# A change to a kernel

A Trainium2 kernel in raw Bass. Each change is traced through the code before it is run; then its result is given, and at the end why.

## The inputs

From the reference program:

~~~python
D_MODEL = 1024
BATCH = 1
SEQ = 256
DEPTH = 2
POOL_GROUPS = 4
POOL_GROUP_DIM = 64
POOL_WINDOWS = (2, 4, 8, 16)
POOL_DIM = POOL_GROUPS * POOL_GROUP_DIM
ATT_HEADS = 8
HEAD_DIM = 64
ATT_DIM = ATT_HEADS * HEAD_DIM
MOBA_BLOCK = 256
MOBA_TOPK = 3
MOBA_Q_CHUNK = 64
ROPE_THETA = 10000.0
SGU_GROUPS = 4
SGU_GROUP_DIM = 64
SGU_DIM = SGU_GROUPS * SGU_GROUP_DIM
SGU_CHUNK = 128
CONV_DIM = 256
CONV_WIDTH = 31
N_BRANCH = 4
FF_DIM = -(-8 * D_MODEL // (3 * 256)) * 256
IN_DIM = POOL_DIM + 3 * ATT_DIM + 2 * SGU_DIM + 2 * CONV_DIM
EPS = 1e-6
NEG = -1e30
kernel_name = 'hybrid_pool_moba_sgu_conv_gated_block'
_drawn_inputs = setup_inputs
def setup_inputs(seed: int = 0) -> dict:
    key = jax.random.key(seed)
    ks = jax.random.split(key, 32)
    L, D = DEPTH, D_MODEL
    def nrm(k, shape, scale):
        return jax.random.normal(k, shape, jnp.float32) * scale
    x = nrm(ks[0], (BATCH, SEQ, D), 1.0)
    positions = (jax.random.randint(ks[1], (BATCH, 1), 0, 1024) + jnp.arange(SEQ)[None, :]).astype(jnp.int32)
    return {
        'x': x,
        'positions': positions,
        'norm_mix_g': 1.0 + nrm(ks[2], (L, D), 0.05),
        'w_in': nrm(ks[3], (L, D, IN_DIM), D ** -0.5),
        'w_gate': nrm(ks[4], (L, D, N_BRANCH * D), D ** -0.5),
        'b_gate': nrm(ks[5], (L, N_BRANCH * D), 0.1),
        'pool_w': nrm(ks[6], (L, POOL_GROUPS, POOL_GROUP_DIM, POOL_GROUP_DIM), POOL_GROUP_DIM ** -0.5),
        'pool_scale': 1.0 + nrm(ks[7], (L, POOL_DIM), 0.1),
        'sgu_norm_g': 1.0 + nrm(ks[8], (L, SGU_DIM), 0.05),
        'sgu_norm_b': nrm(ks[9], (L, SGU_DIM), 0.02),
        'sgu_w': nrm(ks[10], (L, SGU_GROUPS, SGU_CHUNK, SGU_CHUNK), SGU_CHUNK ** -0.5),
        'sgu_b': 1.0 + nrm(ks[11], (L, SGU_GROUPS, SGU_CHUNK), 0.1),
        'conv_w': nrm(ks[12], (L, CONV_WIDTH, CONV_DIM), CONV_WIDTH ** -0.5),
        'conv_b': nrm(ks[13], (L, CONV_DIM), 0.02),
        'conv_norm_g': 1.0 + nrm(ks[14], (L, CONV_DIM), 0.05),
        'conv_norm_b': nrm(ks[15], (L, CONV_DIM), 0.02),
        'w_proj_a': nrm(ks[16], (L, POOL_DIM, D), POOL_DIM ** -0.5),
        'w_proj_b': nrm(ks[17], (L, ATT_DIM, D), ATT_DIM ** -0.5),
        'w_proj_c': nrm(ks[18], (L, SGU_DIM, D), SGU_DIM ** -0.5),
        'w_proj_d': nrm(ks[19], (L, CONV_DIM, D), CONV_DIM ** -0.5),
        'w_o': nrm(ks[20], (L, D, D), D ** -0.5),
        'norm_ffn_g': 1.0 + nrm(ks[21], (L, D), 0.05),
        'w_ffn_in': nrm(ks[22], (L, D, 2 * FF_DIM), D ** -0.5),
        'w_ffn_out': nrm(ks[23], (L, FF_DIM, D), FF_DIM ** -0.5),
        'final_norm_g': 1.0 + nrm(ks[24], (D,), 0.05),
    }
def setup_inputs(seed=0):
    import zlib
    import numpy as np
    out = dict(_drawn_inputs(seed))
    spreads = {}
    factors = {'sgu_norm_g': 3.877,
     'sgu_norm_b': 8.0,
     'conv_b': 3.351,
     'conv_norm_b': 6.914,
     'conv_norm_g': 3.013}
    for name, (base, spread) in spreads.items():
        noise = np.random.default_rng([zlib.crc32(name.encode()), seed]).standard_normal(out[name].shape)
        drawn = base * np.exp(spread * noise) if base else spread * noise
        out[name] = __import__('jax').numpy.asarray(drawn.astype(out[name].dtype))
    for name, factor in factors.items():
        out[name] = (out[name] * factor).astype(out[name].dtype)
    return out
~~~

## The kernel

This version passes the check below. Parts that the changes do not touch are left out, as marked.

~~~python
from contextlib import ExitStack
import numpy as np
import concourse.bass as bass
from concourse import mybir
ALU = mybir.AluOpType
ACT = mybir.ActivationFunctionType
AX = mybir.AxisListType
F32 = mybir.dt.float32
F32R = mybir.dt.float32r
BF16 = mybir.dt.bfloat16
I32 = mybir.dt.int32
P = 128
EPS = 1e-6
NEG = -1e30
WINDOWS = (2, 4, 8, 16)
HEAD_DIM = 64
# ... lines 17 to 23 left out
U_GATE = N_IN
GATE_BRANCH = (0, 2, 1, 3)
U_PROJ_A = U_GATE + 12
U_PROJ_C = U_PROJ_A + 1
U_PROJ_B = U_PROJ_A + 2
U_PROJ_D = U_PROJ_A + 4
U_GATE_D = U_PROJ_A + 5
# ... lines 31 to 40 left out
def gate_of(u):
    if U_GATE <= u < U_PROJ_A:
        i, dp = divmod(u - U_GATE, 4)
        return GATE_BRANCH[i], dp
# ... lines 45 to 47 left out
BANKS = {b: [f"unit{u}" for u in range(U_PROJ_A) if u % 4 == b] + ["A", "B", f"unit{U_GATE_D + b}"] for b in range(4)}
BANKS[2] += ["stat2"]
BANKS[3] += ["R2"]
# ... lines 51 to 60 stand in the diff
ROWS = {"b_gate": (0, 32), "pool_scale": (32, 2), "conv_b": (34, 2), "conv_norm_g": (36, 2),
        "conv_norm_b": (38, 2), "conv_w": (40, 62)}
N_ROWS = 102
DVE_CHAIN_PER_LAYER = 80
POOL_CHAIN_PER_LAYER = 8
PRE_DVE_ROPE = 10
PRE_DVE_OUT = PRE_DVE_ROPE + 14
def build(nc, T, out, inv_freq, inv_count):
    L, D, IN_DIM = T["w_in"].shape
    S = T["x"].shape[1]
    FF = T["w_ffn_out"].shape[1]
    KT = D // P
    TT = S // P
    CW = T["conv_w"].shape[1]
# ... lines 75 to 77 left out
    with ExitStack() as ctx:
        def sb(name, shape, dt=F32):
            return ctx.enter_context(nc.sbuf_tensor(name, shape, dt))
        def sem(name):
            return ctx.enter_context(nc.semaphore(name))
# ... lines 83 to 89 left out
        gates = sb("gates", [P, 4 * KT, S])
        qk = sb("qk", [P, 8, S])
        rot = sb("rot", [P, 2, S])
        v_sb = sb("v_sb", [P, TT, 512])
        y_hi = sb("y_hi", [P, 10, S], F32R)
# ... lines 95 to 102 left out
        sin_r = sb("sin_r", [P, 1, S])
        def part(owner, a, shape):
            flat = owner.rearrange("p k s -> p (k s)") if len(owner.shape) == 3 else owner
# ... lines 106 to 111 stand in the diff
        conv_n = part(sq[:, :, :], 12 * P, [TT, 256])
        E = PAD + S
        g_b = gates[:, KT:2 * KT, :]
        s2, s4 = part(g_b, 0, [2, E]), part(g_b, 2 * E, [2, E])
        s8, s16 = part(g_b, 4 * E, [E]), part(g_b, E, [E])
        conv_p = gates[:, 2 * KT - 2:2 * KT, :]
        g_d = gates[:, 3 * KT:4 * KT, :]
        zv, zu = g_d[:, 0:2, :], g_d[:, 2:4, :]
        yc_f, ya_f, pooled = g_d[:, 4:6, :], g_d[:, 0:2, :], g_d[:, 6:8, :]
        mtmp = part(qk[:, :, :], 0, [2, 2 * S])
        ff_g, ff_u, ff_a = (qk[:, 2 * i:2 * i + 2, :] for i in range(3))
        rows = sb("rows", [N_ROWS, P])
        gain_rows = sb("gain_rows", [2 * L * KT, P])
        gains = sb("gains", [P, 2 * L * KT])
        par = sb("par", [P, N_ROWS])
# ... lines 127 to 129 left out
        sgu_bias = sb("sgu_bias", [P, 2, P])
        pool_w = sb("pool_w", [P, 2, P])
        ws_nat = sb("ws_nat", [P, 4, P])
# ... lines 133 to 141 stand in the diff
        ifreq = sb("ifreq", [P, 1])
        st = sb("st", [P, 16])
        ist = sb("ist", [P, 4], I32)
        rms_t = sb("rms_t", [P, TT])
        diag = sb("diag", [P, TT, P])
        bn6 = sb("bn6", [P, TT, 6])
        mv = sb("mv", [P, TT, 2])
# ... lines 149 to 151 left out
        rden = sb("rden", [P, 4])
        ssq = sb("ssq", [P, 4])
# ... lines 154 to 159 stand in the diff
        bank_free = [sem(f"bank_free{b}") for b in range(8)]
        x_ready = sem("x_ready")
# ... lines 162 to 170 left out
        gate_ready = sem("gate_ready")
# ... lines 172 to 175 left out
        silu_done = sem("silu_done")
        ffa_ready = sem("ffa_ready")
# ... lines 178 to 184 stand in the diff
        vn_ready = sem("vn_ready")
        f_done = sem("f_done")
# ... lines 187 to 202 left out
        merged_ready = sem("merged_ready")
# ... lines 204 to 217 left out
        pre_const = sem("pre_const")
        pre_x0 = sem("pre_x0")
        pre_dve = sem("pre_dve")
        pre_act = sem("pre_act")
        pre_pe = sem("pre_pe")
        out_done = sem("out_done")
        def free_at(l, b, what, after=False):
            return l * len(BANKS[b]) + (BANKS[b].index(what) + (2 if after else 1))
# ... lines 226 to 229 left out
        def low(b):
            return bank[b][:, :].rearrange("p (f s) -> p f s", f=2)
        x_nat = gates[:, 0:8, :].rearrange("p k s -> p (k s)").rearrange("p (t d) -> p t d", t=TT)
        g_fin = gates[:, 8:12, :].rearrange("p k s -> p (k s)")
        o_nat = gates[:, 16:24, :].rearrange("p k s -> p (k s)").rearrange("p (t d) -> p t d", t=TT)
        pos_i = gates[:, 8, :].bitcast(I32)
        junk = gates[:, 24:32, :].rearrange("p k s -> p (k s)").rearrange("p (h n) -> p h n", h=4)
        block = ctx.enter_context(nc.Block())
        @block.sync
        def _(sp):
            for i in range(4):
                cs = slice(i * 2 * P, (i + 1) * 2 * P)
                sp.dma_start(x_nat[:, :, cs], T["x"][0].rearrange("(t p) d -> p t d", p=P)[:, :, cs])\
                    .then_inc(x_in[i], 16)
            def load(l, slot, use, src, n=UC):
                sp.wait_ge(lo_ready[slot], l * USES + use + 1)
# ... lines 246 to 251 stand in the diff
                return T["w_ffn_out"][l].rearrange("(j k p) n -> j p k n", p=P, k=2)[r0]
            def ffn_load(l, kind, j, slot, use):
# ... lines 254 to 257 left out
                else:
                    load(l, slot, use, down(l, j), n=D)
# ... lines 260 to 265 stand in the diff
                        branch, dp = gate_of(u)
                        load(l, slot, use, cols(T["w_gate"], l, branch * D + dp * UC))
                    elif u in (U_PROJ_A, U_PROJ_C, U_PROJ_D):
                        w = T["w_proj_" + {U_PROJ_A: "a", U_PROJ_C: "c", U_PROJ_D: "d"}[u]]
                        load(l, slot, use, w[l].rearrange("(k p) n -> p k n", p=P), n=D)
                    elif u < U_WO:
                        load(l, slot, use, T["w_proj_b"][l].rearrange("(j k p) n -> j p k n", p=P, k=2)[u - U_PROJ_B],
                             n=D)
# ... lines 274 to 277 left out
                with sp.Fori(0, FF_ITERS) as it:
# ... lines 279 to 284 left out
                    j = J_TAIL + c // 3 - (kind == "O") if u < UNITS - 1 else FF_STEPS - 1
                    ffn_load(l, kind, j, u % RING, u // RING)
# ... lines 287 to 296 stand in the diff
            pool.wait_ge(pre_const, 1)
# ... lines 298 to 304 stand in the diff
            nc.gpsimd.memset(pool_w[:, :, :], 0.0)
# ... lines 306 to 322 stand in the diff
            def link(l, ins):
                n[0] += 1
                ins.then_inc(pool_chain, 1)
                pool.wait_ge(pool_chain, l * POOL_CHAIN_PER_LAYER + n[0])
            def conv_taps2(l, w0, w1):
                for w in range(w0, w1):
                    c = ROWS["conv_w"][0] + 2 * w + 1
                    src = conv_h[:, 1, 32 - (CW - 1) + w:32 - (CW - 1) + w + S]
                    if w == 0:
                        ins = nc.gpsimd.tensor_tensor(conv_a[:, 1, :], src, par[:, c:c + 1].to_broadcast([P, S]),
                                                      ALU.mult)
                    else:
# ... lines 335 to 339 left out
                        ins = nc.gpsimd.tensor_tensor(conv_a[:, 1, :], conv_a[:, 1, :], tmp, ALU.add)
                    ins.then_inc(conv_tap2, 1)
            with pool.Fori(0, L) as l:
                pool.wait_ge(params_free, l + 1)
                for name, (r0, k) in ROWS.items():
                    src = T[name][l]
                    if name == "conv_w":
                        src = src.rearrange("w (c p) -> (w c) p", p=P)
                    else:
                        src = src.rearrange("(r p) -> r p", p=P)
                    pool.dma_start(rows[r0:r0 + k, :], src).then_inc(rows_in, 16)
# ... lines 351 to 353 left out
                for g in range(4):
                    half = slice(64 * (g % 2), 64 * (g % 2) + 64)
                    pool.dma_start(sgu_bias[half, g // 2, :], T["sgu_b"][l, g].partition_broadcast(64))\
                        .then_inc(mats_in, 16)
                    pool.dma_start(pool_w[half, g // 2, half], T["pool_w"][l, g]).then_inc(mats_in, 16)
                pool.wait_ge(mats_in, l * (16 * 11) + 16 * 11)
                pool.sem_inc(mats_seen, 1)
                nc.gpsimd.affine_select(out=ws_nat[:, :, :], in_=ws_nat[:, :, :], compare_op=ALU.is_ge, fill=0.0,
                                        base=0, pattern=[[0, 4], [-1, P]], channel_multiplier=1).then_inc(tri_ready, 1)
                pool.wait_ge(bank_free[2], free_at(l, 2, "unit6", True))
# ... lines 364 to 370 left out
                for g, total in enumerate((s2[:, 0], s4[:, 0], s8, s16)):
                    half = slice(64 * (g % 2), 64 * (g % 2) + 64)
# ... lines 373 to 381 left out
                for i in range(8):
                    dp = i % 4
# ... lines 384 to 389 left out
        def _(act):
# ... lines 391 to 399 left out
            def copy(o, i):
                return nc.scalar.activation(o, i, ACT.Copy)
# ... lines 402 to 405 left out
            def xg_hi(l, n, i):
                act.wait_ge(x_ready, l * 8 + (4 * n + i + 1))
                for f in range(2):
                    k = 2 * i + f
                    last = nc.scalar.activation(act_hi[:, k, :], x_res[:, k, :], ACT.Copy,
                                                scale=gains[:, bass.ds(l * KT + (n * L * KT + k), 1)])
                last.then_inc(act_hi_ready, 1)
# ... lines 413 to 416 left out
            def rms_copy(l, n):
                b, what = (6, "R1") if n == 0 else (3, "R2")
                act.wait_ge(rms_done, l * 2 + (n + 1))
                copy(rms_b[:, 0, :], bank[b][:, 0:S]).then_inc(bank_free[b], 1)
            def unit_done(l, u):
                act.wait_ge(w_used[u % RING], l * USES + (u // RING + 2))
            def evac(l, u):
                b = u % 4
                if u < 4:
                    unit_done(l, u)
                    copy(qk[:, 2 * u:2 * u + 2, :], low(b)).then_inc(bank_free[b], 1)
                elif u in (4, 7, 8):
                    unit_done(l, u)
                    act.wait_ge(diag_ready, l * 2 + 1)
                    for t in range(TT):
                        if u == 4:
                            last = nc.scalar.activation(zv[:, t, :], low(b)[:, t, :], ACT.Gelu_apprx_tanh,
                                                        scale=rms_t[:, t:t + 1])
# ... lines 435 to 438 left out
                elif u == 5:
                    act.wait_ge(bank_free[b], free_at(l, b, "unit5", True))
                    nc.scalar.activation(glu_t[:, :, :], glu_t[:, :, :], ACT.Tanh, scale=0.5).then_inc(glu_ready, 1)
                elif u == 9:
                    act.wait_ge(bank_free[b], free_at(l, b, "unit9", True))
                    nc.scalar.activation(zu, zu, ACT.Gelu_apprx_tanh).then_inc(gelu_done, 1)
                elif gate_of(u):
                    branch, dp = gate_of(u)
                    act.wait_ge(bank_free[b], free_at(l, b, f"unit{u}", True))
                    for f in range(2):
                        k = branch * KT + 2 * dp + f
                        last = nc.scalar.activation(gates[:, k, :], gates[:, k, :], ACT.Tanh, scale=0.5,
# ... lines 451 to 458 stand in the diff
                if u == 0:
                    act.wait_ge(par_done, l + 1)
                    copy(par[:, :], bank[6][:, 0:N_ROWS])
                    r0, k = ROWS["b_gate"]
                    nc.scalar.activation(half_bg[:, :], bank[6][:, r0:r0 + k], ACT.Copy, scale=0.5)\
                        .then_inc(bank_free[6], 1)
                    act.wait_ge(bank_free[6], free_at(l, 6, "par", True))
                if u == 2:
                    rms_copy(l, 0)
                if u == 7:
                    act.wait_ge(wst_done, l + 1)
                    copy(wsT[:, :, :], bank[6][:, :].rearrange("p (g s) -> p g s", g=4)).then_inc(bank_free[6], 1)
# ... lines 471 to 479 left out
                if u - 1 in ATT:
                    hp = ATT.index(u - 1)
                    act.wait_ge(rden_ready, l * HP + hp + 1)
                    for i in range(2):
                        for q, (a, b) in enumerate(((0, P), (P, 3 * P))):
                            c = 2 * q + i
                            last = nc.scalar.activation(probs[:, i, a:b], probs[:, i, a:b], ACT.Copy,
                                                        scale=rden[:, c:c + 1])
                    last.then_inc(probs_ready, 1)
                if u - 2 in ATT:
                    hp = ATT.index(u - 2)
                    for i in range(2):
                        act.wait_ge(pt_done, l * 2 * HP + 2 * hp + i + 1)
                        copy(probsT[:, i, :], bank[6 + i][:, 0:3 * P]).then_inc(bank_free[6 + i], 1)
                if u - 3 in ATT:
                    hp = ATT.index(u - 3)
                    act.wait_ge(pv_done, l * HP + hp + 1)
                    copy(y_hi[:, 2 + hp, :], bank[6][:, 0:S]).then_inc(yhi_ready, 1)
                if u == 14:
                    act.wait_ge(yc_ready, l + 1)
                    copy(y_hi[:, 6:8, :], yc_f).then_inc(yhi_ready, 1)
                if u == 16:
                    act.wait_ge(pool_done, l + 1)
                    for f in range(2):
                        c = ROWS["pool_scale"][0] + f
                        last = nc.scalar.activation(ya_f[:, f, :], bank[7][:, f * S:(f + 1) * S], ACT.Copy,
                                                    scale=par[:, c:c + 1])
# ... lines 507 to 509 left out
                if u == 20:
                    act.wait_ge(ct2_done, l + 1)
                    for f in range(2):
                        cg, cb = ROWS["conv_norm_g"][0] + f, ROWS["conv_norm_b"][0] + f
                        last = nc.scalar.activation(yd_f[:, f, :], bank[5][:, f * S:(f + 1) * S], ACT.Identity,
                                                    scale=par[:, cg:cg + 1], bias=par[:, cb:cb + 1])
# ... lines 516 to 527 left out
            def ffn_hi(l, even, j):
                act.wait_ge(ffa_ready, l * FF_STEPS + (j + 1))
                copy(ff_hi[:, 0 if even else 1, :, :], ff_a).then_inc(ffhi_ready, 1)
            act.wait_ge(pre_pe, 1)
            copy(gains[:, :], bank[0][:, 0:2 * L * KT]).then_inc(pre_act, 1)
            act.wait_ge(pre_act, 1)
            with act.Fori(0, L) as l:
# ... lines 535 to 539 left out
                act.wait_ge(pre_dve, PRE_DVE_ROPE)
# ... lines 541 to 564 left out
                        ffn_unit(l, U_LOOP, it * 2 + U_LOOP // RING, it, c)
                for c in range(5):
                    ffn_unit(l, U_TAIL, U_TAIL // RING, FF_ITERS, c)
# ... lines 568 to 573 stand in the diff
                nc.tensor.matmul(o, whi, ahi, start=first, stop=False, skip_group_check=skip)
                nc.tensor.matmul(o, whi, alo, start=False, stop=False, skip_group_check=skip)
                return nc.tensor.matmul(o, wlo, ahi, start=False, stop=last, skip_group_check=skip)
            def weights(l, slot, use):
                pe.wait_ge(lo_ready[slot], l * USES + use + 2)
            def bank_wait(l, b, what):
                pe.wait_ge(bank_free[b], free_at(l, b, what))
            def unit(l, slot, b, a_hi=act_hi, a_lo=act_lo):
# ... lines 582 to 588 left out
            def unit_early(l, slot, b, ready, a_hi=act_hi, a_lo=act_lo):
                hi, lo = kview(w_hi[slot]), kview(w_lo[slot])
                for i in range(KT // 2):
                    pe.wait_ge(act_lo_ready, ready + (i + 1))
# ... lines 593 to 608 left out
            def unit_rows(slot, b0, hi_in, lo_in, first, last_k, done=None, order=range(4), free=None):
                hi, lo = wide(w_hi[slot]), wide(w_lo[slot])
                for nth, dp in enumerate(order):
                    if free is not None:
                        bank_wait(free[0], b0 + dp, free[1])
# ... lines 614 to 621 left out
            def norm_stat(l, n):
                b, what = (7, "stat1") if n == 0 else (2, "stat2")
                bank_wait(l, b, what)
# ... lines 625 to 629 left out
            def norm_rms(l, n):
                b, what = (6, "R1") if n == 0 else (3, "R2")
                bank_wait(l, b, what)
                pe.wait_ge(diag_ready, l * 2 + (n + 1))
                for t in range(TT):
                    last = nc.tensor.matmul(bank[b][:, t * P:t * P + P], ones[:, :], diag[:, t, :], start=True, stop=True)
                last.then_inc(rms_done, 1)
            def misc(l, u):
                if u == 0:
                    pe.wait_ge(rows_in, l * (16 * len(ROWS)) + 16 * len(ROWS))
                    bank_wait(l, 6, "par")
                    nc.tensor.transpose(bank[6][:, 0:N_ROWS], rows[:, :], ident[0:N_ROWS, 0:N_ROWS])\
                        .then_inc(par_done, 1)
                if u == 1:
# ... lines 644 to 656 stand in the diff
                    for g in range(4):
                        last = nc.tensor.transpose(bank[6][:, g * P:(g + 1) * P], ws_nat[:, g, :], ident[:, :])
                    last.then_inc(wst_done, 1)
                if u in ATT:
                    hp = ATT.index(u)
                    if hp == 0:
                        pe.wait_ge(rope_ready, l * 4 + 4)
                    for i in range(2):
# ... lines 665 to 671 stand in the diff
                        nc.tensor.matmul(s_bank[:, P:3 * P], qk[h, hp, P:2 * P], qk[h, 4 + hp, :],
                                         start=False, stop=True, skip_group_check=True).then_inc(s_done, 1)
                if u - 2 in ATT:
                    hp = ATT.index(u - 2)
                    pe.wait_ge(probs_ready, l * HP + hp + 1)
                    for i in range(2):
                        bank_wait(l, 6 + i, f"PT{hp}")
                        for c in range(3):
                            last = nc.tensor.transpose(bank[6 + i][:, c * P:(c + 1) * P], probs[:, i, c * P:(c + 1) * P],
                                                       ident[:, :])
                        last.then_inc(pt_done, 1)
                if u == 13:
                    bank_wait(l, 7, "F")
                    pe.wait_ge(vn_ready, l + 1)
                    pe.wait_ge(bank_free[6], free_at(l, 6, "wsT", True))
                    for g in range(4):
                        for t in range(TT):
                            c0 = (g // 2) * S + t * P
# ... lines 690 to 692 left out
                if u - 3 in ATT:
                    hp = ATT.index(u - 3)
                    for i in range(2):
                        pe.wait_ge(bank_free[6 + i], free_at(l, 6 + i, f"PT{hp}", True))
                        o = bank[6][64 * i:64 * i + 64, :]
                        c0 = (2 * hp + i) * HEAD_DIM
# ... lines 699 to 703 left out
                if u == 16:
                    bank_wait(l, 7, "pool")
# ... lines 706 to 710 left out
                if u == 17:
                    bank_wait(l, 5, "cT1")
# ... lines 713 to 737 left out
            def proj(l, u):
                which, k0, b0, ready = {U_PROJ_A: ("A", 0, 0, 1), U_PROJ_C: ("C", 6, 4, 1), U_PROJ_B: ("B", 2, 0, 2),
                                        U_PROJ_B + 1: ("B", 4, 0, 2), U_PROJ_D: ("D", 8, 4, 3)}[u]
                pe.wait_ge(ylo_ready, l * 3 + ready)
                first, complete = u != U_PROJ_B + 1, u != U_PROJ_B
                unit_rows(u % RING, b0, [y_hi[:, k0 + k, :] for k in range(2)], [y_lo[:, k0 + k, :] for k in range(2)],
                          first, complete, done=pj_done if complete and which != "D" else None,
                          order=ORDER_A if which == "A" else range(4), free=(l, which) if first else None)
            pe.wait_ge(pre_const, 3)
            pe.wait_ge(gain_in, 16 * 2)
            nc.tensor.transpose(bank[0][:, 0:2 * L * KT], gain_rows[:, :], ident[0:2 * L * KT, 0:2 * L * KT])\
                .then_inc(pre_pe, 1)
# ... lines 750 to 757 left out
            pe.wait_ge(pre_act, 1)
            pe.wait_ge(pre_const, 5)
            with pe.Fori(0, L) as l:
                for u in range(U_WO):
                    weights(l, u % RING, u // RING)
                    if u < U_PROJ_A or u >= U_GATE_D:
                        bank_wait(l, u % 4, f"unit{u}")
# ... lines 765 to 773 left out
                for i in range(4):
                    u = U_WO + i
                    weights(l, u % RING, u // RING)
                    pe.wait_ge(bank_free[i], free_at(l, i, f"unit{U_GATE_D + i}", True))
                    if i == 0:
                        unit_early(l, u % RING, i, l * 12 + 4, y_hi, y_lo)
                    else:
                        unit(l, u % RING, i, y_hi, y_lo)
# ... lines 782 to 784 left out
                norm_stat(l, 1)
                ffn_in(l, (U_FFN + 1) % RING, (U_FFN + 1) // RING, 1, 0)
# ... lines 787 to 793 stand in the diff
                        b = 0 if h else 2
                        uses = [use0 + ((c + 3 * h + i) // RING - c // RING) for i in range(3)]
# ... lines 796 to 803 left out
            for n, h in enumerate((0, 2, 1, 3)):
# ... lines 805 to 810 left out
                last.then_inc(pre_pe, 1)
        @block.vector
        def _(dve):
            for s in range(RING):
                dve.sem_inc(lo_ready[s], 1)
            dve.sem_inc(params_free, 1)
# ... lines 817 to 819 left out
            def link(l, ins):
                if l is None:
                    pre[0] += 1
                    ins.then_inc(pre_dve, 1)
                    dve.wait_ge(pre_dve, pre[0])
                else:
                    n[0] += 1
                    ins.then_inc(dve_chain, 1)
# ... lines 828 to 859 left out
            def square_sum(l, n, i):
                dve.wait_ge(sq_done, l * 8 + (4 * n + i + 1))
                link(l, V.tensor_tensor(sq[:, 0:2, :], sq[:, 0:2, :], sq[:, 2 * i:2 * i + 2, :], ALU.add))
                if i == 3:
                    V.tensor_tensor(sq[:, 0, :], sq[:, 0, :], sq[:, 1, :], ALU.add).then_inc(ssum_ready, 1)
            def norm_scale(l, n):
                b, what = (7, "stat1") if n == 0 else (2, "stat2")
                dve.wait_ge(stat_done, l * 2 + (n + 1))
                V.tensor_scalar(st[:, 0:2], bank[b][:, 0:2], 1.0 / D, EPS, ALU.mult, ALU.add).then_inc(bank_free[b], 1)
                dve.wait_ge(bank_free[b], free_at(l, b, what, True))
# ... lines 870 to 877 left out
            def lo_of(o_lo, src, o_hi, count, l):
                dve.wait_ge(yhi_ready, l * 7 + count)
                return V.tensor_tensor(o_lo, src, o_hi.bitcast(F32), ALU.subtract)
            def conv_taps(l, w0, w1):
                for w in range(w0, w1):
                    c = ROWS["conv_w"][0] + 2 * w
                    src = conv_h[:, 0, 32 - (CW - 1) + w:32 - (CW - 1) + w + S]
                    if w == 0:
                        cb = ROWS["conv_b"][0]
                        ins = V.tensor_scalar(conv_a[:, 0, :], src, par[:, c:c + 1], par[:, cb:cb + 1],
                                              ALU.mult, ALU.add)
                    else:
                        dve.wait_ge(conv_tap, l * CW + w)
                        ins = V.scalar_tensor_tensor(conv_a[:, 0, :], src, par[:, c:c + 1], conv_a[:, 0, :],
                                                     ALU.mult, ALU.add)
                    ins.then_inc(conv_tap, 1)
            def misc(l, u):
                if 3 <= u <= 6:
                    i = u - 3
                    if i == 0:
                        dve.wait_ge(bank_free[6], free_at(l, 6, "R1", True))
# ... lines 899 to 913 stand in the diff
                    scaled(glu_t[:, :, :], 1, l).then_inc(bank_free[1], 1)
                if u == 6:
                    dve.wait_ge(glu_ready, l + 1)
                    link(l, V.tensor_scalar(glu_t[:, :, :], glu_t[:, :, :], 0.5, 0.5, ALU.mult, ALU.add))
                    link(l, V.tensor_tensor(glu_t[:, :, :], glu_t[:, :, :], rms_b[:, :, :].to_broadcast([P, 2, S]),
                                            ALU.mult))
                    unit_done(l, 6)
                    V.tensor_tensor(conv_h[:, :, 32:32 + S], glu_t[:, :, :], low(2), ALU.mult)\
                        .then_inc(bank_free[2], 1)
                    dve.wait_ge(bank_free[2], free_at(l, 2, "unit6", True))
# ... lines 924 to 929 left out
                if gate_of(u):
                    branch, dp = gate_of(u)
                    k = branch * KT + 2 * dp
                    unit_done(l, u)
                    scaled(gates[:, k:k + 2, :], u % 4, l).then_inc(bank_free[u % 4], 1)
                if u == 8:
                    dve.wait_ge(bank_free[0], free_at(l, 0, "unit4", True))
# ... lines 937 to 948 left out
                    V.tensor_tensor(zv[:, :, :], zv[:, :, :],
                                    ln_b[:, :].unsqueeze(1).to_broadcast([P, TT, 256]), ALU.add).then_inc(vn_ready, 1)
# ... lines 951 to 973 left out
                if u - 3 in ATT:
                    hp = ATT.index(u - 3)
                    count = (1, 3, 5, 6)[hp]
# ... lines 977 to 1000 left out
                if u == 21:
                    dve.wait_ge(swish_ready, l + 1)
                    link(l, V.tensor_scalar(swish_t[:, :, :], swish_t[:, :, :], 0.5, 0.5, ALU.mult, ALU.add))
                    V.tensor_tensor(yd_f[:, :, :], yd_f[:, :, :], swish_t[:, :, :], ALU.mult).then_inc(yd_ready, 1)
                if u == 23:
                    lo_of(y_lo[:, 8:10, :], yd_f[:, :, :], y_hi[:, 8:10, :], 7, l).then_inc(ylo_ready, 1)
# ... lines 1007 to 1009 left out
            def gated(which, dp, b, o):
                k = {"A": 0, "B": 1, "C": 2, "D": 3}[which] * KT + 2 * dp
                return V.scalar_tensor_tensor(o, gates[:, k:k + 2, :], 1.0, low(b), ALU.add, ALU.mult)
            def merge(l, u):
                if u in (U_PROJ_A, U_PROJ_C, U_PROJ_B + 1):
                    nth, which, b0 = {U_PROJ_A: (0, "A", 0), U_PROJ_C: (1, "C", 4), U_PROJ_B + 1: (2, "B", 0)}[u]
                    if which == "A":
                        dve.wait_ge(gate_ready, l * 16 + 12)
                    for i, dp in enumerate(ORDER_A if which == "A" else range(4)):
# ... lines 1019 to 1022 left out
                        b, m = b0 + dp, gates[:, 2 * dp:2 * dp + 2, :]
                        tmp = mtmp[:, dp % 2, :].rearrange("p (f s) -> p f s", f=2)
                        if which == "A":
                            gated(which, dp, b, m).then_inc(bank_free[b], 1)
                        else:
                            i = 4 * (nth - 1) + dp
                            if i >= 1:
                                dve.wait_ge(madd_done, l * 8 + i)
# ... lines 1031 to 1049 stand in the diff
                    x_update(l, 1, i)
                    if i >= 1:
                        xg_lo(l, 1, i - 1)
                    if i >= 2:
                        square_sum(l, 1, i - 1)
# ... lines 1055 to 1060 stand in the diff
                                y_hi[:, 2 * i:2 * i + 2, :].bitcast(F32), ALU.subtract).then_inc(act_lo_ready, 1)
            def ffn_gate(l, slot, use, even, j):
                b = 0 if even else 2
# ... lines 1064 to 1067 left out
            def ffn_up(l, slot, use, even, j, it):
# ... lines 1069 to 1073 left out
                dve.wait_ge(bank_free[b], l * len(BANKS[b]) + (it + (FFN_FROM[b] + (3 if even else 2))))
                dve.wait_ge(silu_done, l * FF_STEPS + (1 if j is None else j + 1))
                V.tensor_tensor(ff_a, ff_g, ff_u, ALU.mult).then_inc(ffa_ready, 1)
# ... lines 1077 to 1105 left out
            with dve.Fori(0, L) as l:
# ... lines 1107 to 1126 left out
                dve.wait_ge(bank_free[3], free_at(l, 3, "R2", True))
# ... lines 1128 to 1146 left out
                ffn_lo(l, True, FF_STEPS - 1)
            assert n[0] == DVE_CHAIN_PER_LAYER, n[0]
            for i in range(4):
# ... lines 1150 to 1167 stand in the diff
def kernel(**inputs):
    import numpy as _np
# ... lines 1170 to 1174 left out
    for name in _INS:
        a = _np.ascontiguousarray(inputs[name])
        arrays[f"in_{name}"] = a
        T[name] = nc.dram_tensor(f"in_{name}", a.shape, _mybir.dt.from_np(a.dtype), kind="ExternalInput").ap()
    S = inputs["x"].shape[1]
# ... lines 1180 to 1186 stand in the diff
    aps = {}
    for name, a in consts.items():
        arrays[name] = _np.ascontiguousarray(a)
        aps[name] = nc.dram_tensor(name, a.shape, _mybir.dt.float32, kind="ExternalInput").ap()
    out = nc.dram_tensor("out", inputs["x"].shape, _mybir.dt.float32, kind="ExternalOutput").ap()
    build(nc, T, out, aps["inv_freq"], aps["inv_count"])
    r = _run(nc, [arrays], core_ids=[0])
    return r.results[0]["out"]
~~~

## The check

Each version is built for the chip and then run in the instruction-level simulator with its race detector on. The run must end, and the outputs must be finite and agree with the reference within bounds. A version can fail by a data race, a semaphore race, a deadlock, NaN or inf, wrong values, a read of memory that it has not written, or a refusal by the build. The simulator fills memory that was never written with NaN and refuses most reads of bytes that still belong to an earlier tile.

## Change 1, to the kernel above

~~~diff
--- before.py
+++ after.py
@@ -51,10 +51,10 @@
 FFN_FROM = [len(BANKS[b]) for b in range(4)]
 for b in range(4):
     BANKS[b] += [f"ffn{j}" for j in range(b // 2, FF_STEPS, 2)]
-BANKS[4] = ["perm0", "S0", "S1", "S2", "S3", "C", "D"]
-BANKS[5] = ["perm1", "S0", "S1", "S2", "cT1", "S3", "cT2", "C", "D"]
-BANKS[6] = ["par", "R1", "perm2", "wsT", "PT0", "PV0", "PT1", "PV1", "PT2", "PV2", "PT3", "PV3", "C", "D"]
-BANKS[7] = ["stat1", "perm3", "PT0", "F", "PT1", "pool", "PT2", "PT3", "C", "D"]
+BANKS[4] = ["S0", "S1", "S2", "S3", "C", "D"]
+BANKS[5] = ["S0", "S1", "S2", "cT1", "S3", "cT2", "C", "D"]
+BANKS[6] = ["par", "R1", "wsT", "PT0", "PV0", "PT1", "PV1", "PT2", "PV2", "PT3", "PV3", "C", "D"]
+BANKS[7] = ["stat1", "PT0", "F", "PT1", "pool", "PT2", "PT3", "C", "D"]
 ATT = (10, 13, 16, 19)
 TAPS = {7: 5, 9: 3, 10: 1, 11: 3, 12: 4, 13: 2, 14: 5, 15: 4, 16: 4}
 POOL_TAPS_FIRST = 8
@@ -106,6 +106,7 @@
             n = int(np.prod(shape))
             return flat[:, a:a + n].rearrange("p (i j) -> p i j", j=shape[-1]) if len(shape) == 2 else flat[:, a:a + n]
         conv_a, swish_t = rot, rot
+        swapped = gates[:, 0:KT, :]
         glu_t = yd_f
         probs = part(sq[:, :, :], 0, [2, 3 * P])
         probsT = part(sq[:, :, :], 6 * P, [2, 3 * P])
@@ -133,9 +134,8 @@
         wsT = sb("wsT", [P, 4, P])
         ident = sb("ident", [P, P])
         ones = sb("ones", [P, P])
-        zeros = sb("zeros", [P, 2 * S], BF16)
-        rot_perm = sb("rot_perm", [P, P])
-        causal = sb("causal", [P, 384], BF16)
+        zeros = sb("zeros", [P, P], BF16)
+        causal = sb("causal", [P, P], BF16)
         ident16 = sb("ident16", [P, P], BF16)
         angles = sb("angles", [P, 2, S])
         icnt = sb("icnt", [P, 2, S])
@@ -154,6 +154,7 @@
         bank = [ctx.enter_context(nc.psum_tensor(f"bank{b}", [P, 512], F32)) for b in range(8)]
         raw_full = [sem(f"raw_full{s}") for s in range(RING)]
         raw_claimed = sem("raw_claimed")
+        swap_claimed = sem("swap_claimed")
         hi_ready = [sem(f"hi_ready{s}") for s in range(RING)]
         lo_ready = [sem(f"lo_ready{s}") for s in range(RING)]
         w_used = [sem(f"w_used{s}") for s in range(RING)]
@@ -178,7 +179,7 @@
         act_hi_ready = sem("act_hi_ready")
         act_lo_ready = sem("act_lo_ready")
         par_done = sem("par_done")
-        perm_done = sem("perm_done")
+        swap_in = [sem(f"swap_in{i}") for i in range(4)]
         rope_ready = sem("rope_ready")
         tri_ready = sem("tri_ready")
         wst_done = sem("wst_done")
@@ -246,6 +247,15 @@
                 sp.sem_inc(raw_claimed, 1)
                 sp.dma_start(raw[slot][:, :].rearrange("p (k n) -> p k n", n=n), src)\
                     .then_inc(raw_full[slot], 16)
+            def swap(l, i):
+                sp.wait_ge(bank_free[i], free_at(l, i, f"unit{i}", True))
+                sp.sem_inc(swap_claimed, 1)
+                src = qk[:, 2 * i:2 * i + 2, :]
+                for half in range(2):
+                    for head in range(2):
+                        a, b = 64 * head + 32 * half, 64 * head + 32 * (1 - half)
+                        sp.dma_start(swapped[a:a + 32, 2 * i:2 * i + 2, :], src[b:b + 32, :, :])\
+                            .then_inc(swap_in[i], 16)
             def cols(w, l, c0):
                 return w[l].rearrange("(k p) n -> p k n", p=P)[:, :, c0:c0 + UC]
             def down(l, r0):
@@ -260,6 +270,8 @@
             with sp.Fori(0, L) as l:
                 for u in range(U_FFN):
                     slot, use = u % RING, u // RING
+                    if 6 <= u <= 9:
+                        swap(l, u - 6)
                     if u < U_GATE:
                         load(l, slot, use, cols(T["w_in"], l, W_IN_UNITS[u][1]))
                     elif gate_of(u):
@@ -287,10 +299,12 @@
             sp.wait_ge(x_ready, 8 * L)
             sp.dma_start(g_fin, T["final_norm_g"].partition_broadcast(P)).then_inc(gfin_in, 16)
             for t in range(TT):
-                sp.wait_ge(pre_dve, PRE_DVE_OUT + t + 1)
-                sp.dma_start(out[0].rearrange("(t p) d -> t p d", p=P)[t], o_nat[:, t, :])\
-                    .then_inc(out_done, 16)
-            sp.wait_ge(out_done, 16 * TT)
+                for half, (ready, count) in enumerate(((pre_act, 6 + t), (pre_dve, PRE_DVE_OUT + t + 1))):
+                    cs = slice(512 * half, 512 * half + 512)
+                    sp.wait_ge(ready, count)
+                    sp.dma_start(out[0].rearrange("(t p) d -> t p d", p=P)[t, :, cs], o_nat[:, t, cs])\
+                        .then_inc(out_done, 16)
+            sp.wait_ge(out_done, 16 * 2 * TT)
         @block.gpsimd
         def _(pool):
             nc.gpsimd.memset(ident[:, :], 0.0).then_inc(pre_const, 1)
@@ -298,7 +312,6 @@
             nc.gpsimd.affine_select(out=ident[:, :], in_=ident[:, :], compare_op=ALU.not_equal, fill=1.0,
                                     base=0, pattern=[[-1, P]], channel_multiplier=1).then_inc(pre_const, 1)
             nc.gpsimd.memset(ones[:, :], 1.0).then_inc(pre_const, 1)
-            nc.gpsimd.memset(rot_perm[:, :], 0.0)
             nc.gpsimd.memset(causal[:, :], 0.0)
             nc.gpsimd.memset(zeros[:, :], 0.0)
             nc.gpsimd.memset(conv_h[:, :, :], 0.0)
@@ -306,17 +319,8 @@
             nc.gpsimd.memset(xa[:, :, 0:PAD], 0.0).then_inc(pre_const, 1)
             pool.wait_ge(pre_const, 4)
             nc.gpsimd.tensor_copy(ident16[:, :], ident[:, :])
-            for m0 in range(0, P, 32):
-                first = m0 % HEAD_DIM == 0
-                src0 = m0 + 32 if first else m0 - 32
-                blk = rot_perm[:, m0:m0 + 32]
-                nc.gpsimd.affine_select(out=blk, in_=blk, compare_op=ALU.not_equal, fill=-1.0 if first else 1.0,
-                                        base=-src0, pattern=[[-1, 32]], channel_multiplier=1)
-            for c0 in (0, 2 * P):
-                blk = causal[:, c0:c0 + P]
-                last = nc.gpsimd.affine_select(out=blk, in_=blk, compare_op=ALU.is_ge, fill=NEG,
-                                               base=0, pattern=[[-1, P]], channel_multiplier=1)
-            last.then_inc(pre_const, 1)
+            nc.gpsimd.affine_select(out=causal[:, :], in_=causal[:, :], compare_op=ALU.is_ge, fill=NEG,
+                                    base=0, pattern=[[-1, P]], channel_multiplier=1).then_inc(pre_const, 1)
             pool.sem_inc(madd_done, 1)
             pool.dma_start(icnt[:, :, :], inv_count).then_inc(icnt_in, 16)
             n = [0]
@@ -451,8 +455,9 @@
                                                     bias=half_bg[:, k:k + 1])
                     last.then_inc(gate_ready, 1)
                     if branch == 3:
-                        act.wait_ge(merged_ready, l * 4 + dp + 1)
-                        copy(y_hi[:, 2 * dp:2 * dp + 2, :], gates[:, 2 * dp:2 * dp + 2, :]).then_inc(act_hi_ready, 1)
+                        for i in (2, 3) if dp == 3 else (dp - 1,) if dp else ():
+                            act.wait_ge(merged_ready, l * 4 + i + 1)
+                            copy(y_hi[:, 2 * i:2 * i + 2, :], gates[:, 2 * i:2 * i + 2, :]).then_inc(act_hi_ready, 1)
                 elif U_WO <= u < U_FFN:
                     xg_hi(l, 1, u - U_WO)
             def misc(l, u):
@@ -568,6 +573,10 @@
             for n, h in enumerate((0, 2, 1, 3)):
                 act.wait_ge(pre_pe, 2 + n)
                 nc.scalar.activation(junk[:, h, :], bank[h][:, :], ACT.Square, accum_out=ssq[:, h:h + 1]).then_inc(pre_act, 1)
+            act.wait_ge(pre_dve, PRE_DVE_OUT)
+            for h in (0, 2):
+                o = o_nat[:, h // 2, 0:512]
+                nc.scalar.activation(o, o, ACT.Copy, scale=st[:, 2 + h // 2:3 + h // 2]).then_inc(pre_act, 1)
         @block.tensor
         def _(pe):
             def mm3(o, whi, wlo, ahi, alo, first, last, skip=False):
@@ -644,13 +653,6 @@
                     norm_stat(l, 0)
                 if u == 2:
                     norm_rms(l, 0)
-                if 3 <= u <= 6:
-                    i = u - 3
-                    bank_wait(l, 4 + i, f"perm{i}")
-                    pe.wait_ge(bank_free[i], free_at(l, i, f"unit{i}", True))
-                    nc.tensor.matmul(bank[4 + i][:, :], rot_perm[:, :],
-                                     qk[:, 2 * i:2 * i + 2, :].rearrange("p f s -> p (f s)"),
-                                     start=True, stop=True).then_inc(perm_done, 1)
                 if u == 7:
                     bank_wait(l, 6, "wsT")
                     pe.wait_ge(tri_ready, l + 1)
@@ -665,7 +667,9 @@
                         bank_wait(l, 4 + i, f"S{hp}")
                         h = slice(64 * i, 64 * i + 64)
                         s_bank = bank[4 + i]
-                        nc.tensor.matmul(s_bank[:, 0:3 * P], ident16[:, :], causal[:, :], start=True, stop=False,
+                        nc.tensor.matmul(s_bank[:, 0:P], ident16[:, :], causal[:, :], start=True, stop=False,
+                                         skip_group_check=True)
+                        nc.tensor.matmul(s_bank[:, 2 * P:3 * P], ident16[:, :], causal[:, :], start=False, stop=False,
                                          skip_group_check=True)
                         nc.tensor.matmul(s_bank[:, 0:P], qk[h, hp, 0:P], qk[h, 4 + hp, 0:P], start=False, stop=False,
                                          skip_group_check=True)
@@ -787,7 +791,7 @@
                 norm_rms(l, 1)
                 for b in range(4, 8):
                     pe.wait_ge(bank_free[b], free_at(l, b, "D", True))
-                    nc.tensor.matmul(bank[b][:, :], zeros[:, 0:P], zeros[:, :], start=True, stop=False,
+                    nc.tensor.matmul(bank[b][:, 0:1], zeros[:, 0:P], zeros[:, 0:1], start=True, stop=False,
                                      skip_group_check=True)
                 def ffn_pair(l, c, use0, it):
                     for h in range(2):
@@ -899,15 +903,10 @@
                         dve.wait_ge(table_ready, l + 1)
                         link(l, V.tensor_tensor(cos_r[:, :, :], cos_r[:, :, :], rms_b[:, :, :], ALU.mult))
                         link(l, V.tensor_tensor(sin_r[:, :, :], sin_r[:, :, :], rms_b[:, :, :], ALU.mult))
-                    else:
-                        dve.wait_ge(rope_ready, l * 4 + i)
-                    r = rot[:, :, :]
-                    dst = qk[:, 2 * i:2 * i + 2, :]
-                    dve.wait_ge(perm_done, l * 4 + i + 1)
-                    V.tensor_tensor(r, low(4 + i), sin_r[:, :, :].to_broadcast([P, 2, S]), ALU.mult)\
-                        .then_inc(bank_free[4 + i], 1)
+                    r, dst = swapped[:, 2 * i:2 * i + 2, :], qk[:, 2 * i:2 * i + 2, :]
+                    dve.wait_ge(swap_in[i], l * 64 + 64)
+                    V.tensor_tensor(r, r, sin_r[:, :, :].to_broadcast([P, 2, S]), ALU.mult)
                     link(l, V.tensor_tensor(dst, dst, cos_r[:, :, :].to_broadcast([P, 2, S]), ALU.mult))
-                    dve.wait_ge(bank_free[4 + i], free_at(l, 4 + i, f"perm{i}", True))
                     V.tensor_tensor(dst, dst, r, ALU.add).then_inc(rope_ready, 1)
                 if u == 5:
                     unit_done(l, 5)
@@ -1031,19 +1030,17 @@
                             gated(which, dp, b, tmp).then_inc(bank_free[b], 1)
                 if U_GATE_D <= u < U_WO:
                     dp = u - U_GATE_D
-                    b, m, g = 4 + dp, gates[:, 2 * dp:2 * dp + 2, :], gates[:, 3 * KT + 2 * dp:3 * KT + 2 * dp + 2, :]
-                    if dp == 0:
+                    if dp == 1:
                         dve.wait_ge(madd_done, l * 8 + 9)
-                    else:
-                        merged_lo(l, dp - 1)
+                    if dp >= 1:
+                        merge_d(l, dp - 1)
                     if dp < 3:
                         split(l, (u + 3) % RING, (u + 3) // RING)
-                    dve.wait_ge(gate_ready, l * 16 + (13 + dp))
-                    gated("D", dp, b, g).then_inc(bank_free[b], 1)
-                    dve.wait_ge(bank_free[b], free_at(l, b, "D", True))
-                    V.tensor_tensor(m, m, g, ALU.add).then_inc(merged_ready, 1)
-                    if dp == 3:
-                        merged_lo(l, 3)
+                    else:
+                        merge_d(l, 3)
+                        merged_lo(l, 2)
+                    if dp >= 1:
+                        merged_lo(l, 3 if dp == 3 else dp - 1)
                 if U_WO <= u < U_FFN:
                     i = u - U_WO
                     unit_done(l, u)
@@ -1055,6 +1052,12 @@
                     if i == 3:
                         xg_lo(l, 1, 3)
                         square_sum(l, 1, 3)
+            def merge_d(l, i):
+                b, m, g = 4 + i, gates[:, 2 * i:2 * i + 2, :], gates[:, 3 * KT + 2 * i:3 * KT + 2 * i + 2, :]
+                dve.wait_ge(gate_ready, l * 16 + (13 + i))
+                gated("D", i, b, g).then_inc(bank_free[b], 1)
+                dve.wait_ge(bank_free[b], free_at(l, b, "D", True))
+                V.tensor_tensor(m, m, g, ALU.add).then_inc(merged_ready, 1)
             def merged_lo(l, i):
                 dve.wait_ge(act_hi_ready, l * 12 + (4 + i + 1))
                 V.tensor_tensor(y_lo[:, 2 * i:2 * i + 2, :], gates[:, 2 * i:2 * i + 2, :],
@@ -1150,18 +1153,18 @@
                 y_wait(L, i)
                 x_update(L, 0, i)
             dve.wait_ge(gfin_in, 16)
+            for n, h in enumerate((0, 2)):
+                dve.wait_ge(pre_pe, 2 + n)
+                V.tensor_tensor(o_nat[:, h // 2, 0:512], bank[h][:, :], g_fin[:, 0:512], ALU.mult)
             dve.wait_ge(pre_act, 5)
             pre[0] = PRE_DVE_ROPE
             link(None, V.tensor_tensor(st[:, 0:2], ssq[:, 0:4:2], ssq[:, 1:4:2], ALU.add))
             link(None, V.tensor_scalar(st[:, 0:2], st[:, 0:2], 1.0 / D, EPS, ALU.mult, ALU.add))
             rsqrt(None, st[:, 2:4], st[:, 0:2], st[:, 4:6], ist[:, 0:2])
             assert pre[0] == PRE_DVE_OUT, pre[0]
-            for h in range(4):
-                ins = V.scalar_tensor_tensor(o_nat[:, h // 2, 512 * (h % 2):512 * (h % 2) + 512], bank[h][:, :],
-                                             st[:, 2 + h // 2:3 + h // 2], g_fin[:, 512 * (h % 2):512 * (h % 2) + 512],
-                                             ALU.mult, ALU.mult)
-                if h % 2:
-                    ins.then_inc(pre_dve, 1)
+            for h in (1, 3):
+                V.scalar_tensor_tensor(o_nat[:, h // 2, 512:1024], bank[h][:, :], st[:, 2 + h // 2:3 + h // 2],
+                                       g_fin[:, 512:1024], ALU.mult, ALU.mult).then_inc(pre_dve, 1)
 _INS = ["x", "positions", "norm_mix_g", "w_in", "w_gate", "b_gate", "pool_w", "pool_scale", "sgu_norm_g",
         "sgu_norm_b", "sgu_w", "sgu_b", "conv_w", "conv_b", "conv_norm_g", "conv_norm_b", "w_proj_a",
         "w_proj_b", "w_proj_c", "w_proj_d", "w_o", "norm_ffn_g", "w_ffn_in", "w_ffn_out", "final_norm_g"]
@@ -1180,7 +1183,7 @@
     half = HEAD_DIM // 2
     freq = (1.0 / (_np.float32(ROPE_THETA) ** (_np.arange(half, dtype=_np.float32) / half))).astype(_np.float32)
     consts = {
-        "inv_freq": _np.tile(freq, P // half).reshape(P, 1),
+        "inv_freq": _np.tile(_np.concatenate([-freq, freq]), P // HEAD_DIM).reshape(P, 1),
         "inv_count": _np.stack([_np.repeat([1.0 / _np.minimum(_np.arange(S) + 1, w) for w in WINDOWS[2 * f:2 * f + 2]],
                                            P // 2, axis=0) for f in range(2)], axis=1).astype(_np.float32),
     }
~~~

### Trace

1. The hunks, in order.
- BANKS[4..7]: the four `perm` entries go.
- `swapped = gates[:, 0:KT, :]`, a new alias.
- `zeros` and `causal` become [P, P]; `rot_perm` goes.
- New semaphores `swap_claimed` and `swap_in[0..3]`; `perm_done` goes.
- SP: `swap(l, i)` at u = 6..9, four DMAs from `qk` to `swapped`.
- SP tail: four half-row output DMAs, waiting on `pre_act` and `pre_dve`.
- Pool: no `rot_perm`; one causal `affine_select`.
- ACT branch 3: `y_hi` copies one unit later.
- ACT tail: two in-place scalings of `o_nat`.
- PE: rope matmuls removed, two causal matmuls, one-column seed of banks 4..7.
- DVE: rope from `swapped`; `merge_d` one unit later; tail multiplies banks 0 and 2 early.
- `inv_freq` negated on each head's first half.

2. Bank counts. Each `perm{i}` entry had one increment, the rope multiply's `.then_inc(bank_free[4 + i], 1)`, and that is gone too. Bank 4 now has S0, S1, S2, S3, C, D: six entries. "S0" in layer 0 asks for 0+1 = 1, and in layer 1 for 6+1 = 7. In bank 7 "PT0" has index 1 and asks for 2, met after `stat1`. In bank 6 "wsT" has index 2 and asks for 3, met after par and R1. The removed waits named only `perm` entries, `perm_done` and the `rope_ready` guard on `rot`. The counts agree.

3. Does the swap DMA overwrite live bytes? `gates[:, 0:8]` held `x_nat` before layer 0 and merged data in layer 0's mix phase. SP first waits `free_at(l, i, f"unit{i}", True)`, raised by ACT's copy of unit i. That copy follows PE's unit i, which follows the preamble transposes and, in layer 1, the previous layer's x updates. ACT's `y_hi` copies precede it on its own queue, and DVE's `merged_lo` and Pool's adds precede the x updates. Gate A writes these columns through DVE only after the rope on the same queue. The destination is free.

4. Is the swap complete and correct? For head 0, half 0: a = 0, b = 32. For half 1: a = 32, b = 0. Head 1 gives 64←96 and 96←64. All 128 partitions are written. Four DMAs add 64 to `swap_in[i]`, and DVE waits `l * 64 + 64`: 64, then 128. Only the full sum passes, so the shared semaphore cannot pass early, and the in-place write of `qk` waits for the DMA reads.

5. Can SP and DVE block each other? DVE at u=3 waits for swap 0, which SP issues before load 6. Load 5 needs only an earlier split of its slot. Swap 3 at u=9 needs only unit 3 evacuated, and DVE needs it at u=6. The split call at `(u + 3)` shows that DVE runs splits ahead. RING's value is left out; the printed waits show no cycle.

6. Rope on DVE: `r*sin` has no increment, the linked `dst*cos` does, then `dst + r`. Is `r` visible? ACT, DVE and Pool queues are strict FIFO, and DVE has an intervening instruction plus a completion wait on it. The Trainium skill's VectorE page says one intervening DVE op or a semaphore removes the stale read. Link counts per layer stay unchanged: one per i, plus two at i=0.

7. Signs. The old `rot_perm` gave −x2 on the first half and +x1 on the second. Now the negated frequency leaves cos even and turns sin negative on the first half, the same formula. The range reduction of angles is left out, so its handling of negative values cannot be checked here.

8. Scores. The first causal matmul has `start=True` and clears the bank's bits. The second, at 2P:3P, finds clear bits and overwrites. The product into 0:P accumulates. The product into P:3P overwrites P:2P and adds to 2P:3P. The seed `bank[b][:, 0:1]` clears the whole 2 KiB bank over all four quadrants, so later `start=False` writes overwrite first and then add. The PSUM page of the Trainium skill supports both. `zeros[:, 0:P]` fits its new width.

9. Pool constants: `pre_const` still reaches 5. The causal memset precedes `wait_ge(pre_const, 4)`, so the select reads written data.

10. Merge D by hand. dp=0: DVE splits. dp=1: waits `madd_done` 9, `merge_d(0)` waits gate 13, then split, then `merged_lo(0)` waits ACT's copy of i=0. ACT at dp=1 raises gate 14 before waiting `merged_ready` 1. dp=2 is alike with i=1. dp=3: `merge_d(2)` and `merge_d(3)` wait gates 15 and 16, and ACT raises 16 before its waits for 3 and 4. Scaling of unit dp preceded the merge in the old order, since the old merge waited on gate 13+dp. `act_lo_ready` still rises in order 0, 1, 2, 3. No cycle.

11. Output tail, counts. `pre_act` is 1 after gains, 5 after four squares, and 6 and 7 after the scalings. SP waits 6+t for the left half and `PRE_DVE_OUT + t + 1` for the right. ACT's scaling waits `PRE_DVE_OUT`, after DVE's early multiplies on a FIFO queue. ACT and DVE then touch disjoint column halves. The byte order holds.

12. Output tail, banks. PE raises `pre_pe` for banks in order 0, 2, 1, 3. ACT: `act.wait_ge(pre_pe, 2 + n)`, then Square on `bank[h][:, :]`. DVE, newly: `dve.wait_ge(pre_pe, 2 + n)`, then `V.tensor_tensor(o_nat[:, h // 2, 0:512], bank[h][:, :], g_fin...)`. For n=0 both wait for 2 and both read all 512 columns of bank 0 on all partitions; for n=1 both wait for 3 and read bank 2. Is anything between them? `dve.wait_ge(pre_act, 5)` comes after the early multiplies. It formerly stood before every DVE bank read in this tail.

13. Could `gfin_in` separate them? SP starts `g_fin` after its wait for `x_ready` 8L, which stands behind all its weight loads, yet well before the final x updates. DVE therefore most likely stands at the same `pre_pe` wait as ACT, and both start together. The PSUM page counts ScalarE-read against VectorE-read on one bank and quadrant as a collision, with wrong data read. Nothing orders the pair.

14. Weighing. The unordered double read of banks 0 and 2 is the one concrete fault; it is a conflict of reads, so its detection depends on the checker counting reads against reads. The negative angles are a lesser risk in unseen lines. The swap, bank counts and merge order close. The forecast is a PSUM bank conflict between ACT's Square and DVE's early multiply.

Verdict before the run: it fails with a data race (chance of passing: 42 in 100).

### Result

The version failed with a data race.

~~~text
PsumBankConflict: PSUM bank conflict (core 0): Activation READ(bank0) and the earlier DVE READ(bank0) both use PSUM bank 0, partitions 0-31, and nothing orders them: the earlier instruction is DVE instruction #710 and engine Activation is only synchronized with DVE instructions through #707.
Prior Instruction I-5986 : DVE TensorTensor wait:S[pre_pe]>=2 out=[dt.float32@gates_set+4096:[[8192, 128], [1, 512]]] in=[dt.float32@bank0_set:[[512, 128], [1, 512]], dt.float32@gates_set+2048:[[8192, 128], [1, 512]]] op=AluOpType.mult 
Current Instruction I-1658 : ACT Activation wait:S[pre_pe]>=2 out=[dt.float32@gates_set+6144:[[8192, 128], [1, 512]], dt.float32@ssq_set:[[4, 128], [1, 1]]] in=[dt.float32@bank0_set:[[512, 128], [1, 512]], 0, 1, 0] func=ActivationFunctionType.Square  update:S[pre_act]++1
~~~

## Trying a fix

Step 12, with step 13, found it: DVE's TensorTensor (#710) and ACT's Square both read bank0 on `pre_pe` >= 2, and bank 2 is alike at 3. Waiting for `pre_act` 2 and 3, raised by those Squares, separates both pairs and keeps the early multiplies.

~~~diff
--- before.py
+++ after.py
@@ -1155,5 +1155,5 @@
             dve.wait_ge(gfin_in, 16)
             for n, h in enumerate((0, 2)):
-                dve.wait_ge(pre_pe, 2 + n)
+                dve.wait_ge(pre_act, 2 + n)
                 V.tensor_tensor(o_nat[:, h // 2, 0:512], bank[h][:, :], g_fin[:, 0:512], ALU.mult)
             dve.wait_ge(pre_act, 5)
~~~

`pre_act` is 1 after gains, 2 after the Square of bank 0 and 3 after that of bank 2, so each DVE read follows ACT's and, through ACT's own wait, PE's writes. The Squares wait only on PE, so no cycle arises, and the later increments follow in ACT's order. What remains is a wrong value hidden until now, likeliest from the negative angles in left-out range reduction; a pass is expected. Chance of passing: 83 in 100.

The patched version passed the check.

The run confirms that the two waits on `pre_act` order the reads of banks 0 and 2, and that no other fault shows in this check; the patched version was not run on a chip. The patch cures the fault. It gives up the overlap of each early multiply with the Square of its own bank. The negative angles, which the forecast feared in left-out lines, caused no failure here.

## Why change 1 failed

The rule is the PSUM page's: two engines may not use one bank and quadrant at once, reads included. It measured ScalarE-read with VectorE-read raising `PSUM_COLLISION` and returning mostly wrong data, so results on a chip can be wrong when the two overlap. Before the change `dve.wait_ge(pre_act, 5)` held all of DVE's output reads behind all four Squares.

The trace in hindsight. Steps 12 and 13 decided it, and the message confirms bank 0. Step 14's doubt, "its detection depends on the checker counting reads against reads", is settled: the checker does count them.

Step 2 is false in "The removed waits named only `perm` entries, `perm_done` and the `rope_ready` guard on `rot`": PE's removed `pe.wait_ge(bank_free[i], free_at(l, i, f"unit{i}", True))` named `unit{i}`. SP's `swap` now makes that wait, so nothing is lost by it. Step 1's "one unit later" is false for i = 3, whose merge and `y_hi` copy stay at dp = 3, as step 10 shows. Step 10 holds: at dp=3 the order is `merge_d(2)`, `merge_d(3)`, `merged_lo(2)`, `merged_lo(3)`, which has no cycle.

Step 8 is inexact in "so later `start=False` writes overwrite first and then add": the seed sets the bit of column 0, so the first later write there adds onto the seed's zero. The sum is the same.

Steps 5 and 7 rested on left-out lines, RING and the angle reduction. The patched version keeps the swap and the negated frequencies and passes, so neither fails this check. Step 13's "most likely" timing was a guess and was not needed.

To carry over. When a change moves an engine's PSUM read earlier, past a wait, check that something orders the read against every access by another engine to the same bank and quadrant. Here both reads were released by the same semaphore count, but any unordered pair is at fault: two reads by ScalarE and VectorE of one bank and quadrant need an order as much as a write and a read do.
